# A change to a kernel

A Trainium2 kernel in raw Bass. Each change is traced through the code before it is run; then its result is given, and at the end why.

## The inputs

From the reference program:

~~~python
D_MODEL = 1024
BATCH = 1
SEQ = 512
DEPTH = 2
GRID_W = 64
CTX_LEN = 256
HEAD_DIM = 64
A_HEADS = 8
A_KV_HEADS = 2
C_HEADS = 8
C_KV_HEADS = 2
WINDOW = 128
BLOCK = 128
BRANCH_WIDTH = A_HEADS * HEAD_DIM
B_WIDTH = BRANCH_WIDTH
CONV_W = 3
N_BRANCH = 3
N_MOD = 6
ROPE_THETA = 10000.0
PEER_HEADS = 8
N_KEYS = 128
N_EXPERTS = N_KEYS * N_KEYS
PEER_TOPK = 16
PEER_QDIM = 256
PEER_BLOCK = 128
IN_COLS = (A_HEADS + 2 * A_KV_HEADS + C_HEADS + 2 * C_KV_HEADS) * HEAD_DIM + 3 * B_WIDTH + N_BRANCH * D_MODEL
DEEPNORM_ALPHA = (2 * DEPTH) ** 0.25
DEEPNORM_BETA = (8 * DEPTH) ** -0.25
LN_EPS = 1e-6
RMS_EPS = 1e-6
NEG_INF = -1e30
ATTN_SCALE = HEAD_DIM ** -0.5
kernel_name = 'hybrid_dit_gqa_conv_swa_peer'
_drawn_inputs = setup_inputs
def setup_inputs(seed: int = 0) -> dict:
    key = jax.random.key(seed)
    ks = jax.random.split(key, 21)
    L = DEPTH
    D = D_MODEL
    def nrm(k, shape, scale):
        return jax.random.normal(k, shape, jnp.float32) * scale
    return {
        'x': nrm(ks[0], (BATCH, SEQ, D), 1.0),
        'c': nrm(ks[1], (BATCH, D), 1.0),
        'ctx': nrm(ks[2], (BATCH, CTX_LEN, D), 1.0),
        'c_ctx': nrm(ks[3], (D,), 1.0),
        'w_mod': nrm(ks[4], (L, D, N_MOD * D), 0.5 * D ** -0.5),
        'b_mod': nrm(ks[5], (L, N_MOD * D), 0.02),
        'w_in': nrm(ks[6], (L, D, IN_COLS), D ** -0.5),
        'q_norm': 1.0 + nrm(ks[7], (L, HEAD_DIM), 0.02),
        'k_norm': 1.0 + nrm(ks[8], (L, HEAD_DIM), 0.02),
        'conv_w': nrm(ks[9], (L, CONV_W, B_WIDTH), CONV_W ** -0.5),
        'sink': nrm(ks[10], (L, C_HEADS), 0.5),
        'w_branch': nrm(ks[11], (L, N_BRANCH, BRANCH_WIDTH, D), DEEPNORM_BETA * BRANCH_WIDTH ** -0.5),
        'w_out': nrm(ks[12], (L, D, D), DEEPNORM_BETA * D ** -0.5),
        'ln1_g': 1.0 + nrm(ks[13], (L, D), 0.02),
        'ln1_b': nrm(ks[14], (L, D), 0.02),
        'w_pq': nrm(ks[15], (L, D, PEER_HEADS * PEER_QDIM), D ** -0.5),
        'sub_keys': nrm(ks[16], (L, PEER_HEADS, 2, N_KEYS, PEER_QDIM // 2), (PEER_QDIM // 2) ** -0.5),
        'u_tab': nrm(ks[17], (L, N_EXPERTS, D), D ** -0.5),
        'v_tab': nrm(ks[18], (L, N_EXPERTS, D), DEEPNORM_BETA * PEER_HEADS ** -0.5),
        'ln2_g': 1.0 + nrm(ks[19], (L, D), 0.02),
        'ln2_b': nrm(ks[20], (L, D), 0.02),
    }
def setup_inputs(seed=0):
    import zlib
    import numpy as np
    out = dict(_drawn_inputs(seed))
    spreads = {}
    factors = {'ctx': 8.0, 'c_ctx': 7.128, 'b_mod': 7.952, 'q_norm': 8.0, 'k_norm': 8.0, 'sink': 64.0}
    for name, (base, spread) in spreads.items():
        noise = np.random.default_rng([zlib.crc32(name.encode()), seed]).standard_normal(out[name].shape)
        drawn = base * np.exp(spread * noise) if base else spread * noise
        out[name] = __import__('jax').numpy.asarray(drawn.astype(out[name].dtype))
    for name, factor in factors.items():
        out[name] = (out[name] * factor).astype(out[name].dtype)
    return out
~~~

## The kernel

This version passes the check below. Parts that the changes do not touch are left out, as marked.

~~~python
from contextlib import ExitStack, contextmanager
import concourse.bass as bass
from concourse import mybir
P = 128
D = 1024
KD = D // P
LAYERS = 2
LAT, CTX = 4, 2
TILES = LAT + CTX
TOK = TILES * P
HD = 64
HEADS = 8
KV = 2
BW = HEADS * HD
BC = BW // P
QKV = 3 * BW
SCALE = HD ** -0.5
ALPHA = (2 * LAYERS) ** 0.25
EPS = 1e-6
# ... lines 20 to 28 left out
GR = 4
# ... lines 30 to 36 left out
ds = bass.ds
# ... lines 38 to 40 left out
    def inc(self, ins):
        ins.then_inc(self.sem, 1)
        self.k += 1
    def wait(self, alone=None):
        self.eng.wait_ge(self.sem, self.base + self.k)
        if alone is not None:
            self.eng.sem_inc(alone, 1)
    @contextmanager
    def loop(self, start, n, per):
        base, k = self.base, self.k
        with self.eng.Fori(start, start + n) as r:
            self.base, self.k = base + k + (r - start) * per, 0
            yield r
            assert self.k == per, ("increments of a round", self.k, "not", per)
        self.base, self.k = base, k + n * per
def hybrid_dit_peer(nc, x, ctx, cc, w_mod, b_mod, w_qkv, q_norm, k_norm, conv_w, sink, w_conv, w_gb,
                    w_out, ln1_g, ln1_b, w_pq, sub_keys, u_tab, v_tab, ln2_g, ln2_b, rope_c, rope_s,
                    out):
    with ExitStack() as stack:
        def sb(name, shape, dt=F32):
            return stack.enter_context(nc.sbuf_tensor(name, shape, dt))
        def sem(name):
            return stack.enter_context(nc.semaphore(name))
        x_all = sb("x_all", [P, TILES, D])
        ident = sb("ident", [P, P])
# ... lines 66 to 70 left out
        qn = sb("qn", [P, LAYERS, HD])
        kn = sb("kn", [P, LAYERS, HD])
        sinks = sb("sinks", [P, LAYERS, HEADS])
        nsink = sb("nsink", [P, LAYERS, HEADS])
        convw = sb("convw", [P, LAYERS, BC, 3])
# ... lines 76 to 78 left out
        ss = sb("ss", [P, 16])
        rstd = sb("rstd", [P, 16])
# ... lines 81 to 90 left out
        def region(kb, *shape):
            n = 1
            for s in shape:
                n *= s
            a0 = int(kb * 256)
            assert a0 + n <= AK * 256, (kb, shape)
            v = arena[:, a0:a0 + n]
            if len(shape) == 2:
                return v.rearrange("p (a b) -> p a b", b=shape[1])
            if len(shape) == 3:
                return v.rearrange("p (a b c) -> p a b c", b=shape[1], c=shape[2])
            return v
        xT = region(0, KD, TOK)
        wqkv = region(24, KD, QKV)
        rows1 = region(72, 4, D)
        xm = region(88, D)
        xTs = region(92, KD, P)
        qTa = region(96, BC, TOK)
        qTc = region(108, BC, TOK)
        kTa = region(120, KV, TOK)
        kTc = region(126, KV, 8 * P)
        va = region(134, TILES, P)
        vc = region(137, 8, P)
        pq_a = region(141, BW)
        pkv = region(143, BW)
        pq_c = region(145, BW)
        rt = region(147, BW)
        rq_a = region(149, BW)
        rq_c = region(151, BW)
        rk = region(153, BW)
# ... lines 121 to 123 left out
        qz = [region(72 + 4 * b, HEADS, P) for b in range(2)]
        pr = [region(80 + 3 * b, TILES * P) for b in range(2)]
# ... lines 126 to 135 stand in the diff
        mT = region(96, KD, TOK)
        wout = region(120, KD, D)
# ... lines 138 to 174 left out
        ps = stack.enter_context(nc.psum_tensor("ps", [P, 8 * BW], F32))
        def bank(b, lo=0, hi=BW):
            return ps[:, b * BW + lo:b * BW + hi]
# ... lines 178 to 183 left out
        s = {n: sem(n) for n in (
            "x_in small_in ident_made consts_made wqkv_in c_in c_sig c_silu bmod_in0 bmod_in1 wmod_in0 wmod_in1 "
# ... lines 186 to 192 stand in the diff
            "v_turn idx_staged f_read x_new x_out").split()}
        u_in = [sem(f"u_in{k}") for k in range(UR)]
        v_in = [sem(f"v_in{k}") for k in range(VR)]
        CREDIT = {"p_done": 2, "pta_done": 1, "ptb_done": 1, "pv_mm": 2, "y_done": 1, "yT_done": 1,
                  "m_evac": 2, "b_mm": 2, "dots_done": UR, "v_used": VR, "mod_done": 2, "mod_out0": 16, "mod_out1": 16,
# ... lines 198 to 211 stand in the diff
            for n in OWNER[who].split():
                if CREDIT[n]:
# ... lines 214 to 219 stand in the diff
        width = [TOK, LAT * P]
        live = [TILES, LAT]
        block = stack.enter_context(nc.Block())
        @block.sync
        def _(sp):
# ... lines 225 to 252 left out
            def mixer(l):
# ... lines 254 to 260 left out
                else:
                    sp.dma_start(x_all[:, 0:LAT, :], x.rearrange("o (t p) d -> p (o t) d", p=P)).then_inc(s["x_in"], 16)
                    sp.dma_start(x_all[:, LAT:TILES, :], ctx.rearrange("o (t p) d -> p (o t) d", p=P)).then_inc(s["x_in"], 16)
                    for dst, src in ((ropec[:], rope_c), (ropes[:], rope_s), (convw[:], conv_w)):
                        sp.dma_start(dst, src).then_inc(s["small_in"], 16)
                    for dst, src in ((qn, q_norm), (kn, k_norm), (sinks, sink)):
                        for ll in range(LAYERS):
                            sp.dma_start(dst[:, ll, :], row_of(src[ll:ll + 1, :])[:, 0, :]).then_inc(s["small_in"], 16)
# ... lines 269 to 286 stand in the diff
                n0 = n_tiles[l]
# ... lines 288 to 292 left out
                for j, src in enumerate((ln2_g, ln2_b)):
                    sp.dma_start(ln2[:, j, :], row_of(src[l:l + 1])[:, 0, :]).then_inc(s["ln2_in"], 16)
# ... lines 295 to 373 left out
        def _(pe):
# ... lines 375 to 377 left out
            def mm(o, lhsT, rhs, first=True, last=True):
                return nc.tensor.matmul(o, lhsT, rhs, start=first, stop=last, skip_group_check=True)
# ... lines 380 to 385 left out
            def modulation(l):
                pe.wait_ge(s["c_silu"], 1)
# ... lines 388 to 420 stand in the diff
                    hh = HEADS * u + h
# ... lines 422 to 434 left out
                first = 0 if lat and branch == 0 else 1 if lat else 4
# ... lines 436 to 441 stand in the diff
                        m = nc.tensor.transpose(bank(4 + j // 4, (j % 4) * P, (j % 4 + 1) * P),
                                                pr[h % 2][:, j * P:(j + 1) * P], ident[:])
                    m.then_inc(s["pt_mm"], 1)
                def values(h):
# ... lines 446 to 451 left out
                    for j in range(first, TILES):
# ... lines 453 to 456 left out
                        else:
# ... lines 458 to 485 stand in the diff
                    m = mm(bank(b), lhs(k), rhs[:, k, 0:LAT * P], k == 0, k == n - 1)
                if l == 0:
# ... lines 488 to 507 stand in the diff
                        b, i = e6 % 2, e6 % 3
                        pe.wait_ge(s[f"gbw_in{b}"], 16 * (12 * l + 3 * r + e6 // 2 + 1))
                        need(pe, "m_evac", e - 1)
                        over_tokens(l, 4 * b, lambda k: gbw[b][:, k, :], xT, KD).then_inc(s["g_mm"], 1)
                        over_tokens(l, 4 * b + 2, lambda k: gbw[b][:, KD + k, :], yT[i], BC).then_inc(s["b_mm"], 1)
            def project_out(l):
                pe.wait_ge(s["mT_done"], 24 * (l + 1))
                pe.wait_ge(s["wout_in"], 16 * (l + 1))
                for t in range(live[l]):
                    need(pe, "y_read", n_tiles[l] + t - 1)
# ... lines 518 to 580 left out
            def peer(l):
# ... lines 582 to 587 left out
                    tile(n0 + t)
# ... lines 589 to 601 stand in the diff
        @block.scalar
        def _(act):
            give_credits(act, "act")
            def copy(o, i, name):
# ... lines 606 to 639 stand in the diff
                    hh = HEADS * u + h
# ... lines 641 to 645 left out
                def evacuate(h):
                    hh = HEADS * u + h
                    act.wait_ge(s["pt_mm"], hh + 1)
                    need(act, "pv_mm", hh - 1)
                    copy(pts[h % 2][:, 4:6, :].rearrange("p a b -> p (a b)"), bank(5, 0, 2 * P), "ptb_done")
# ... lines 651 to 658 stand in the diff
                    act.wait_ge(s["es_in"], (u + 1) // 2)
# ... lines 660 to 666 stand in the diff
                        u = n_att[l] + 2 * t
# ... lines 668 to 678 stand in the diff
                        e = 24 * l + 6 * r + e6
# ... lines 680 to 684 left out
            def std(n):
                act.wait_ge(s["var_done"], n + 1)
                nc.scalar.activation(sd[:, 1:2], sd[:, 0:1], ACT.Sqrt).then_inc(s["std_done"], 1)
# ... lines 688 to 740 left out
            def peer(l):
# ... lines 742 to 747 left out
                    tile(n0 + t, norm0 + t - 1)
# ... lines 749 to 761 stand in the diff
                peer(l)
        @block.vector
        def _(dve):
# ... lines 765 to 776 left out
            def rope(o, q, t, n, dup):
                q4 = q.rearrange("p (h f) -> p h f", f=HD)
                r4 = rt[:, 0:n * HD].rearrange("p (h f) -> p h f", f=HD)
                c = ropec[:, ds(t, 1), :].to_broadcast([P, n, HD])
                q5 = q.rearrange("p (h a s f) -> p h a s f", a=2, s=2, f=16)
                r5 = rt[:, 0:n * HD].rearrange("p (h a s f) -> p h a s f", a=2, s=2, f=16)
                for half in range(2):
                    sn = ropes[:, ds(t, 1), :].rearrange("p o (a s f) -> p o a s f", a=2, s=2)[:, :, :, half, :]
                    ch.inc(v.tensor_tensor(r5[:, :, :, half, :], q5[:, :, :, 1 - half, :],
                                           sn.to_broadcast([P, n, 2, 16]), ALU.mult))
                ch.wait()
                ch.inc(v.tensor_tensor(q4, q4, c, ALU.mult))
                ch.wait()
                return q4, r4
            def norm(q, n, at, g):
                q3 = q.rearrange("p (h f) -> p h f", f=HD)
                ch.inc(v.tensor_tensor(q3, q3, rstd[:, at:at + n].rearrange("p (h o) -> p h o", o=1).to_broadcast([P, n, HD]), ALU.mult))
                ch.wait()
                ch.inc(v.tensor_tensor(q3, q3, g.rearrange("p (o f) -> p o f", o=1).to_broadcast([P, n, HD]), ALU.mult))
                ch.wait()
            def squares(q, n, at):
                r = rt[:, 0:n * HD]
                ch.inc(v.tensor_tensor(r, q, q, ALU.mult))
# ... lines 800 to 863 stand in the diff
                    dve.wait_ge(s["s_mm"], hh + 1)
# ... lines 865 to 875 left out
                def evacuate(h):
                    hh = HEADS * u + h
                    if first < 4:
                        dve.wait_ge(s["pt_mm"], hh + 1)
                        need(dve, "pv_mm", hh - 1)
                        v.tensor_copy(pts[h % 2][:, first:4, :].rearrange("p a b -> p (a b)"), bank(4, first * P, BW)
                                      ).then_inc(s["pta_done"], 1)
                    else:
                        dve.sem_inc(s["pta_done"], 1)
# ... lines 885 to 890 stand in the diff
                if branch == 1:
                    v.tensor_tensor(es[:], nm[:], sinks[:, l, :], ALU.add).then_inc(s["es_in"], 1)
# ... lines 893 to 899 left out
                v.tensor_tensor(ysb[branch].rearrange("p (h f) -> p h f", f=HD), bank(6).rearrange("p (h f) -> p h f", f=HD),
# ... lines 901 to 906 stand in the diff
                if l == 0:
# ... lines 908 to 913 stand in the diff
                need(dve, "qTc_done", TILES + LAT * l)
                for (lo, n, lat), per in zip(((0, LAT, True), (LAT, CTX, False))[:2 - l], pers):
                    with ch.loop(lo, n, per) as t:
# ... lines 917 to 946 stand in the diff
                    for e6 in range(6):
# ... lines 948 to 952 left out
                        branch = ps[:, (4 * b + 2) * BW:(4 * b + 2) * BW + w]
                        if i == 0:
                            v.tensor_tensor(o, sg[b][:, 0:w], branch, ALU.mult).then_inc(s["m_evac"], 1)
# ... lines 956 to 958 left out
                            v.tensor_tensor(mtmp[:, 0:w], sg[b][:, 0:w], branch, ALU.mult).then_inc(s["m_evac"], 1)
# ... lines 960 to 1155 left out
            for l in range(LAYERS):
# ... lines 1157 to 1164 left out
                    dve.wait_ge(s["x_in"], 32)
                    dve.wait_ge(s["small_in"], 16 * 9)
# ... lines 1167 to 1179 stand in the diff
def _rope_tables():
    import numpy as np
    quarter = HD // 4
    row = np.repeat(np.arange(LAT * P // 64), 64)
    col = np.tile(np.arange(64), LAT * P // 64)
# ... lines 1185 to 1194 left out
def kernel(x, c, ctx, c_ctx, w_mod, b_mod, w_in, q_norm, k_norm, conv_w, sink, w_branch, w_out, ln1_g, ln1_b,
# ... lines 1196 to 1202 left out
    L = LAYERS
# ... lines 1204 to 1214 left out
    branch = np.asarray(w_branch).reshape(L, 3, BC, P, KD, P).transpose(0, 4, 1, 3, 2, 5)
# ... lines 1216 to 1230 left out
~~~

## The check

Each version is built for the chip and then run in the instruction-level simulator with its race detector on. The run must end, and the outputs must be finite and agree with the reference within bounds. A version can fail by a data race, a semaphore race, a deadlock, NaN or inf, wrong values, a read of memory that it has not written, or a refusal by the build. The simulator fills memory that was never written with NaN and refuses most reads of bytes that still belong to an earlier tile. The race detector takes semaphore waits and drains, with what follows from them, as order. Queue order serves between TensorE's matmuls and transposes, except in the row-tile case below; on another engine it does not order a compute instruction's write after an earlier compute instruction's read, whatever the distance. It also counts as data races, when nothing orders them, two engines on one PSUM bank and 32-partition quadrant, reads included; two matmuls from different row tiles of one tiling mode into one bank and quadrant; and two Pool instructions in which different Q7 cores both read or both write the same 16 partitions, the cores being counted from each operand's start partition. A wait on an engine's compute instruction covers its earlier compute instructions. Most reads of SBUF or PSUM bytes last written under another tensor's name are refused, padding included.

## Change 1, to the kernel above

~~~diff
--- before.py
+++ after.py
@@ -126,10 +126,11 @@
         pts = [region(86 + 3 * b, TILES, P) for b in range(2)]
         ysb = [region(92 + 2 * b, BW) for b in range(2)]
         yT = [region(24 + 12 * b, BC, TOK) for b in range(3)]
-        wcv = [region(154 + 4 * b, KD, P) for b in range(4)]
-        zb = region(72, 772)
-        xbs = region(76, TOK)
-        ycv = region(79, TOK)
+        wcv = [region(158 + 4 * b, KD, P) for b in range(3)]
+        zb = region(141, 772)
+        xbs = region(145, TOK)
+        ycv = region(148, TOK)
+        cw = sb("cw", [P, 3])
         gbw = [region(60 + 6 * b, KD + BC, P) for b in range(2)]
         sg = [region(82 + 3 * b, TOK) for b in range(2)]
         mtmp = region(88, TOK)
@@ -186,7 +187,7 @@
             "mod_mm mod_done mod_out0 mod_out1 rows1_in xm_done xt_mm xts_done xt_copied qa_mm kv_mm qc_mm qa_sb kv_sb "
             "qc_sb ss_done sd_done rqa_done rk_done rqc_done ta_mm tk_mm tc_mm qTa_done kT_done qTc_done "
             "v_chain pads_done qz_done s_mm nm_done p_done pt_mm pta_done ptb_done pv_mm es_in es_done y_done yt_mm yT_done "
-            "wcv_in0 wcv_in1 wcv_in2 wcv_in3 cv_used xb_mm gc_mm gb_mm xbs_done cv_done yb_done "
+            "wcv_in0 wcv_in1 wcv_in2 xb_mm gc_mm gb_mm xbs_done zb_done yb_done "
             "gbw_in0 gbw_in1 g_mm b_mm sg_done m_evac mT_done wout_in rows2_in y_mm var_done std_done y_read x_mid "
             "wpq_in keys_in ln2_in prow_in g2_in hn_done ht_mm hT_done q_mm q_copied qT_mm qT_copied sc_mm sc_copied "
             "top_done exp_done idx_done gate_done dots_done gelu_done coef_done diag_done v_used pool_turn "
@@ -198,14 +199,14 @@
                   "mod_mm": 2, "xts_done": 1, "xt_mm": 1, "xt_copied": 1, "qa_sb": 1, "kv_sb": 1, "qc_sb": 1,
                   "qa_mm": 1, "kv_mm": 1, "qc_mm": 1, "rqa_done": 1, "rk_done": 1, "rqc_done": 1,
                   "ta_mm": 1, "tk_mm": 1, "tc_mm": 1, "qTa_done": 1, "kT_done": 1, "qTc_done": 1,
-                  "y_read": 2, "cv_done": 1, "hT_done": 1, "ht_mm": 1, "q_mm": 1, "q_copied": 1, "qT_mm": 1,
+                  "y_read": 2, "yb_done": 1, "hT_done": 1, "ht_mm": 1, "q_mm": 1, "q_copied": 1, "qT_mm": 1,
                   "qT_copied": 1, "sc_mm": 1, "sc_copied": 1, "top_done": 1, "idx_done": 1, "f_read": 1,
                   "idx_staged": 0, "x_new": 1, "hn_done": 1, "exp_done": 1, "yt_mm": 1, "gate_done": 1}
         OWNER = {
             "pe": "pv_mm b_mm v_used mod_mm xt_mm qa_mm kv_mm qc_mm ta_mm tk_mm tc_mm ht_mm q_mm qT_mm sc_mm yt_mm",
             "act": "p_done ptb_done yT_done xts_done qa_sb kv_sb qc_sb qTa_done kT_done qTc_done hT_done q_copied "
                    "qT_copied sc_copied exp_done",
-            "dve": "pta_done y_done m_evac dots_done mod_done xt_copied rqa_done rk_done rqc_done y_read cv_done "
+            "dve": "pta_done y_done m_evac dots_done mod_done xt_copied rqa_done rk_done rqc_done y_read yb_done "
                    "top_done idx_done f_read x_new hn_done gate_done",
             "sp": "mod_out0 mod_out1"}
         def give_credits(eng, who):
@@ -214,6 +215,19 @@
                     eng.sem_inc(s[n], CREDIT[n])
         def need(eng, name, n):
             eng.wait_ge(s[name], n + CREDIT.get(name, 0))
+        assert LAT == BC
+        CV = ("xb_mm", "gc_mm", "gb_mm")
+        CV_READ = ("xbs_done", "zb_done", "yb_done")
+        CV_SLOTS = 5
+        LAST_SLOT = 2 * HEADS - 1
+        cv_parts = [2, 1]
+        cv_before = [0, 2 * BC]
+        def cv_step(l, slot):
+            if slot == 2 * CV_SLOTS:
+                return None
+            kind, i = divmod(slot - (slot > 2 * CV_SLOTS), CV_SLOTS)
+            return (kind, *(((0, 0, 3), (0, 3, 6), (0, 6, 8), (1, 0, 4), (1, 4, 8)),
+                            ((0, 0, 2), (0, 2, 4), (0, 4, 6), (0, 6, 7), (0, 7, 8)))[l][i])
         MOD_HEADS = 5
         n_att = [HEADS * 0, 12]
         n_tiles = [0, TILES]
@@ -269,18 +283,18 @@
                     modulation(l)
                     mod_rows(l)
                     sp.dma_start(wqkv, w_qkv[l]).then_inc(s["wqkv_in"], 16)
-                need(sp, "yT_done", n_att[l] + 2 * live[l])
-                for e in range(3 * BC):
-                    if e >= 4:
-                        sp.wait_ge(s["cv_used"], 3 * BC * l + e - 3)
-                    sp.dma_start(wcv[e % 4], w_conv[l, e]).then_inc(s[f"wcv_in{e % 4}"], 16)
-                sp.dma_start(wout, w_out[l]).then_inc(s["wout_in"], 16)
+                for c in range(BC):
+                    for j in range(3):
+                        if c:
+                            sp.wait_ge(s[CV[j]], cv_before[l] + cv_parts[l] * c)
+                        sp.dma_start(wcv[j], w_conv[l, 3 * c + j]).then_inc(s[f"wcv_in{j}"], 16)
                 with sp.Fori(0, 12) as r:
                     for b in range(2):
                         need(sp, "b_mm", 24 * l + 2 * r + b - 1)
                         sp.dma_start(gbw[b], w_gb[l, ds(2 * r + b, 1)].rearrange("o p k n -> p (o k) n")
                                      ).then_inc(s[f"gbw_in{b}"], 16)
-                sp.wait_ge(s["cv_used"], 3 * BC * (l + 1))
+                need(sp, "yT_done", n_att[l] + 2 * live[l])
+                sp.dma_start(wout, w_out[l]).then_inc(s["wout_in"], 16)
                 for j, src in enumerate((mod_row(l, 0, G1), mod_row(l, 1, G1), row_of(ln1_g[l:l + 1]), row_of(ln1_b[l:l + 1]))):
                     sp.dma_start(rows2[:, j, :], src[:, 0, :]).then_inc(s["rows2_in"], 16)
             def peer(l):
@@ -388,33 +402,53 @@
                 with pe.Fori(0, MODS // 2) as r:
                     for b in range(2):
                         mod_block(l, r, b)
-            def project(l, lo, n, with_q):
-                with pe.Fori(lo, lo + n) as t:
-                    i = TILES * l + t
-                    pe.wait_ge(s["xm_done"], i + 1)
-                    need(pe, "xts_done", i)
+            def turn_x(l, t):
+                i = TILES * l + t
+                pe.wait_ge(s["xm_done"], i + 1)
+                need(pe, "xts_done", i)
+                for k in range(KD):
+                    m = nc.tensor.transpose(bank(0, k * P, (k + 1) * P), xm[:, k * P:(k + 1) * P], ident[:])
+                m.then_inc(s["xt_mm"], 1)
+            def turn_qk(l, t, src, done, b, name, copied):
+                i = TILES * l + t
+                need(pe, done, i + 1)
+                need(pe, copied, i)
+                for k in range(BC):
+                    m = nc.tensor.transpose(bank(b, k * P, (k + 1) * P), src[:, k * P:(k + 1) * P], ident[:])
+                m.then_inc(s[name], 1)
+            def turn_q(l, t):
+                turn_qk(l, t, rq_a, "rqa_done", 5, "ta_mm", "qTa_done")
+                turn_qk(l, t, rq_c, "rqc_done", 6, "tc_mm", "qTc_done")
+            def project_tile(l, t, with_q, q_before, x_after):
+                i = TILES * l + t
+                def product(b, name, copied):
+                    need(pe, copied, i)
                     for k in range(KD):
-                        m = nc.tensor.transpose(bank(0, k * P, (k + 1) * P), xm[:, k * P:(k + 1) * P], ident[:])
-                    m.then_inc(s["xt_mm"], 1)
-                    need(pe, "xts_done", i + 1)
-                    pe.wait_ge(s["wqkv_in"], 16 * (l + 1))
-                    for b, name, copied in ((1, "kv_mm", "kv_sb"), (0, "qa_mm", "qa_sb"), (2, "qc_mm", "qc_sb")):
-                        if b != 1 and not with_q:
-                            continue
-                        need(pe, copied, i)
-                        for k in range(KD):
-                            m = mm(bank(2 + b), xTs[:, k, :], wqkv[:, k, b * BW:(b + 1) * BW], k == 0, k == KD - 1)
-                        m.then_inc(s[name], 1)
-                    for src, done, b, name, copied in ((rk, "rk_done", 7, "tk_mm", "kT_done"), (rq_a, "rqa_done", 5, "ta_mm", "qTa_done"),
-                                                       (rq_c, "rqc_done", 6, "tc_mm", "qTc_done")):
-                        if b != 7 and not with_q:
-                            continue
-                        need(pe, done, i + 1)
-                        need(pe, copied, i)
-                        for k in range(BC):
-                            m = nc.tensor.transpose(bank(b, k * P, (k + 1) * P), src[:, k * P:(k + 1) * P], ident[:])
-                        m.then_inc(s[name], 1)
-            def attend(u, t, branch, lat, yt_before):
+                        m = mm(bank(2 + b), xTs[:, k, :], wqkv[:, k, b * BW:(b + 1) * BW], k == 0, k == KD - 1)
+                    m.then_inc(s[name], 1)
+                need(pe, "xts_done", i + 1)
+                product(1, "kv_mm", "kv_sb")
+                if q_before:
+                    turn_q(l, t - 1)
+                if x_after:
+                    turn_x(l, t + 1)
+                if with_q:
+                    product(0, "qa_mm", "qa_sb")
+                    product(2, "qc_mm", "qc_sb")
+                turn_qk(l, t, rk, "rk_done", 7, "tk_mm", "kT_done")
+            def project(l):
+                turn_x(l, 0)
+                pe.wait_ge(s["wqkv_in"], 16 * (l + 1))
+                project_tile(l, 0, True, False, True)
+                with pe.Fori(1, live[l] - (l == 0)) as t:
+                    project_tile(l, t, True, True, True)
+                if l == 0:
+                    project_tile(l, TILES - 1, True, True, False)
+                    turn_q(l, TILES - 1)
+                else:
+                    project_tile(l, LAT, False, True, True)
+                    project_tile(l, LAT + 1, False, False, False)
+            def attend(l, u, t, branch, lat, yt_before):
                 kT, v = (kTa, va) if branch == 0 else (kTc, vc)
                 local = lat and branch == 1
                 def scores(h):
@@ -436,6 +470,8 @@
                 def turn_p(h):
                     hh = HEADS * u + h
                     need(pe, "p_done", hh + 1)
+                    if h == 0:
+                        need(pe, "yT_done", u)
                     need(pe, "pta_done", hh)
                     need(pe, "ptb_done", hh)
                     for j in range(first, TILES):
@@ -458,28 +494,52 @@
                             vj = v[:, j + 2, g * HD:(g + 1) * HD]
                         m = mm(bank(6, h * HD, (h + 1) * HD), pts[h % 2][:, j, :], vj, j == first, j == TILES - 1)
                     m.then_inc(s["pv_mm"], 1)
+                if lat:
+                    convolve(l, t, HEADS * branch)
                 pe.wait_ge(s["qz_done"], u + 1)
                 for h in range(HEADS + 2):
                     if h < HEADS:
                         scores(h)
-                    if h == 2 and yt_before:
+                    if h == 0 and yt_before:
                         turn_y(u - 1, 1 - branch)
+                    if lat and 0 < h < HEADS and HEADS * branch + h < LAST_SLOT:
+                        convolve(l, t, HEADS * branch + h)
                     if h >= 2:
                         values(h - 2)
                     if 1 <= h <= HEADS:
                         turn_p(h - 1)
+                if lat and branch == 1:
+                    convolve(l, t, LAST_SLOT)
             def turn_y(u, branch):
                 need(pe, "y_done", u + 1)
                 need(pe, "yT_done", u)
                 for k in range(BC):
-                    m = nc.tensor.transpose(bank(7, k * P, (k + 1) * P), ysb[branch][:, k * P:(k + 1) * P], ident[:])
+                    m = nc.tensor.transpose(bank(4, k * P, (k + 1) * P), ysb[branch][:, k * P:(k + 1) * P], ident[:])
                 m.then_inc(s["yt_mm"], 1)
+            def convolve(l, c, slot):
+                step = cv_step(l, slot)
+                if step is None:
+                    return
+                kind, part, k0, k1 = step
+                if k0 == 0:
+                    if kind == 0 and part == 0:
+                        need(pe, "yb_done", cv_before[l] + cv_parts[l] * c)
+                    elif part == 0:
+                        need(pe, CV_READ[kind - 1], cv_before[l] + cv_parts[l] * (c + 1))
+                    else:
+                        need(pe, CV_READ[kind], cv_before[l] + cv_parts[l] * c + 1)
+                    pe.wait_ge(s[f"wcv_in{kind}"], 16 * (BC * l + c + 1))
+                at = (slice(0, LAT * P), slice(LAT * P, TOK))[part]
+                for k in range(k0, k1):
+                    m = mm(bank(7, 0, at.stop - at.start), wcv[kind][:, k, :], xT[:, k, at], k == 0, k == KD - 1)
+                if k1 == KD:
+                    m.then_inc(s[CV[kind]], 1)
             def attention(l):
                 for lo, n, lat in ((0, LAT, True), (LAT, CTX, False))[:2 - l]:
                     with pe.Fori(lo, lo + n) as t:
                         u = n_att[l] + 2 * t
-                        attend(u, t, 0, lat, False)
-                        attend(u + 1, t, 1, lat, True)
+                        attend(l, u, t, 0, lat, False)
+                        attend(l, u + 1, t, 1, lat, True)
                         turn_y(u + 1, 1)
             def over_tokens(l, b, lhs, rhs, n):
                 for k in range(n):
@@ -488,20 +548,9 @@
                     for k in range(n):
                         m = mm(bank(b + 1, 0, CTX * P), lhs(k), rhs[:, k, LAT * P:TOK], k == 0, k == n - 1)
                 return m
-            def convolution(l):
-                for c in range(BC):
-                    if c or l:
-                        need(pe, "cv_done", BC * l + c)
-                    for j, name in enumerate(("xb_mm", "gc_mm", "gb_mm")):
-                        e = 3 * c + j
-                        pe.wait_ge(s[f"wcv_in{e % 4}"], 16 * (3 * l + e // 4 + 1))
-                        m = over_tokens(l, 2 * j, lambda k: wcv[e % 4][:, k, :], xT, KD)
-                        m.then_inc(s[name], 1)
-                        pe.wait_ge(s[name], BC * l + c + 1)
-                        pe.sem_inc(s["cv_used"], 1)
             def merge(l):
-                need(pe, "cv_done", BC * (l + 1))
-                pe.wait_ge(s["yb_done"], BC * (l + 1))
+                need(pe, "yb_done", cv_before[l] + cv_parts[l] * BC)
+                need(pe, "yT_done", n_att[l] + 2 * live[l])
                 with pe.Fori(0, 4) as r:
                     for e6 in range(6):
                         e = 24 * l + 6 * r + e6
@@ -589,13 +638,8 @@
                 tile(n0 + live[l] - 1, True, l == 0)
             modulation(0)
             for l in range(LAYERS):
-                if l == 0:
-                    project(l, 0, TILES, True)
-                else:
-                    project(l, 0, LAT, True)
-                    project(l, LAT, CTX, False)
+                project(l)
                 attention(l)
-                convolution(l)
                 merge(l)
                 project_out(l)
                 peer(l)
@@ -606,34 +650,52 @@
                 nc.scalar.copy(o, i).then_inc(s[name], 1)
             act.wait_ge(s["c_in"], 16)
             nc.scalar.activation(csig[:], ccol[:], ACT.Sigmoid).then_inc(s["c_sig"], 1)
-            def project(l, lo, n, with_q):
-                with act.Fori(lo, lo + n) as t:
-                    i = TILES * l + t
-                    need(act, "xt_mm", i + 1)
-                    need(act, "xt_copied", i)
-                    need(act, "kv_mm", i)
-                    if with_q:
-                        need(act, "qa_mm", i)
-                        need(act, "qc_mm", i)
-                    copy(xTs.rearrange("p a b -> p (a b)"), ps[:, 0:D], "xts_done")
-                    for src, dst, m, done, name in ((3, pkv, "kv_mm", "rk_done", "kv_sb"), (2, pq_a, "qa_mm", "rqa_done", "qa_sb"),
-                                                    (4, pq_c, "qc_mm", "rqc_done", "qc_sb")):
-                        if src != 3 and not with_q:
-                            continue
-                        need(act, m, i + 1)
-                        need(act, done, i)
-                        copy(dst, bank(src), name)
-                    act.wait_ge(s["ss_done"], i + 1)
-                    nc.scalar.activation(rstd[:, 0:10], ss[:, 0:10], ACT.Sqrt).then_inc(s["sd_done"], 1)
-                    need(act, "tk_mm", i + 1)
-                    col = lambda b: ds(b * P, P)
-                    kv = bank(7).rearrange("p (g c) -> p g c", g=4)
-                    nc.scalar.copy(kTa[:, :, col(t)], kv[:, 0:2, :])
-                    copy(kTc[:, :, col(t + 1 + t // LAT)], kv[:, 2:4, :], "kT_done")
-                    if with_q:
-                        for b, dst, m, name in ((5, qTa, "ta_mm", "qTa_done"), (6, qTc, "tc_mm", "qTc_done")):
-                            need(act, m, i + 1)
-                            copy(dst[:, :, col(t)], bank(b).rearrange("p (g c) -> p g c", g=4), name)
+            def copy_x(l, t):
+                i = TILES * l + t
+                need(act, "xt_mm", i + 1)
+                need(act, "xt_copied", i)
+                need(act, "kv_mm", i)
+                q = TILES + LAT if isinstance(t, int) and l == 1 and t > LAT else i
+                need(act, "qa_mm", q)
+                need(act, "qc_mm", q)
+                copy(xTs.rearrange("p a b -> p (a b)"), ps[:, 0:D], "xts_done")
+            def copy_q(l, t):
+                i = TILES * l + t
+                for b, dst, m, name in ((5, qTa, "ta_mm", "qTa_done"), (6, qTc, "tc_mm", "qTc_done")):
+                    need(act, m, i + 1)
+                    copy(dst[:, :, ds(t * P, P)], bank(b).rearrange("p (g c) -> p g c", g=4), name)
+            def project_tile(l, t, with_q, q_before, x_after):
+                i = TILES * l + t
+                def evacuate(src, dst, m, done, name):
+                    need(act, m, i + 1)
+                    need(act, done, i)
+                    copy(dst, bank(src), name)
+                evacuate(3, pkv, "kv_mm", "rk_done", "kv_sb")
+                if q_before:
+                    copy_q(l, t - 1)
+                if with_q:
+                    evacuate(2, pq_a, "qa_mm", "rqa_done", "qa_sb")
+                act.wait_ge(s["ss_done"], i + 1)
+                nc.scalar.activation(rstd[:, 0:10], ss[:, 0:10], ACT.Sqrt).then_inc(s["sd_done"], 1)
+                if with_q:
+                    evacuate(4, pq_c, "qc_mm", "rqc_done", "qc_sb")
+                if x_after:
+                    copy_x(l, t + 1)
+                need(act, "tk_mm", i + 1)
+                kv = bank(7).rearrange("p (g c) -> p g c", g=4)
+                nc.scalar.copy(kTa[:, :, ds(t * P, P)], kv[:, 0:2, :])
+                copy(kTc[:, :, ds((t + 1 + t // LAT) * P, P)], kv[:, 2:4, :], "kT_done")
+            def project(l):
+                copy_x(l, 0)
+                project_tile(l, 0, True, False, True)
+                with act.Fori(1, live[l] - (l == 0)) as t:
+                    project_tile(l, t, True, True, True)
+                if l == 0:
+                    project_tile(l, TILES - 1, True, True, False)
+                    copy_q(l, TILES - 1)
+                else:
+                    project_tile(l, LAT, False, True, True)
+                    project_tile(l, LAT + 1, False, False, False)
             def attend(u, t, branch, lat, l, yt_before):
                 first = 0 if lat and branch == 0 else 1 if lat else 4
                 def exp(h):
@@ -651,8 +713,10 @@
                 for h in range(HEADS + 1):
                     if h < HEADS:
                         exp(h)
-                    if h == 3 and yt_before:
+                    if h == 0 and yt_before:
                         evacuate_y(u - 1, t, 1 - branch)
+                    if lat and h < HEADS:
+                        convolve(l, t, HEADS * branch + h)
                     if h >= 1:
                         evacuate(h - 1)
                 if branch == 1:
@@ -660,7 +724,13 @@
                     nc.scalar.activation(es[:], es[:], ACT.Exp).then_inc(s["es_done"], 1)
             def evacuate_y(u, t, branch):
                 need(act, "yt_mm", u + 1)
-                copy(yT[2 * branch][:, :, ds(t * P, P)], bank(7).rearrange("p (a b) -> p a b", b=P), "yT_done")
+                copy(yT[2 * branch][:, :, ds(t * P, P)], bank(4).rearrange("p (a b) -> p a b", b=P), "yT_done")
+            def convolve(l, c, slot):
+                kind, part, _, k1 = cv_step(l, slot) or (3, 0, 0, 0)
+                if kind == 0 and k1 == KD:
+                    need(act, "xb_mm", cv_before[l] + cv_parts[l] * c + part + 1)
+                    at = (slice(0, LAT * P), slice(LAT * P, TOK))[part]
+                    copy(xbs[:, at], bank(7, 0, at.stop - at.start), "xbs_done")
             def attention(l):
                 for lo, n, lat in ((0, LAT, True), (LAT, CTX, False))[:2 - l]:
                     with act.Fori(lo, lo + n) as t:
@@ -668,11 +738,6 @@
                         attend(u, t, 0, lat, l, False)
                         attend(u + 1, t, 1, lat, l, True)
                         evacuate_y(u + 1, t, 1)
-            def convolution(l):
-                for c in range(BC):
-                    act.wait_ge(s["xb_mm"], BC * l + c + 1)
-                    need(act, "cv_done", BC * l + c)
-                    copy(xbs[:, 0:width[l]], ps[:, 0:width[l]], "xbs_done")
             def merge(l):
                 with act.Fori(0, 4) as r:
                     for e6 in range(6):
@@ -749,13 +814,8 @@
                 tile(n0 + live[l] - 1, norm0 + live[l] - 2, True)
                 std(norm0 + live[l] - 1)
             for l in range(LAYERS):
-                if l == 0:
-                    project(l, 0, TILES, True)
-                else:
-                    project(l, 0, LAT, True)
-                    project(l, LAT, CTX, False)
+                project(l)
                 attention(l)
-                convolution(l)
                 merge(l)
                 with act.Fori(0, live[l]) as t:
                     std(2 * n_tiles[l] + t)
@@ -800,64 +860,81 @@
                 ch.wait()
                 ch.inc(v.tensor_reduce(ss[:, at:at + n], r.rearrange("p (h f) -> p h f", f=HD), AX, ALU.add))
                 ch.wait()
-            def project(l, lo, n, with_q, per):
-                with ch.loop(lo, n, per) as t:
-                    i = TILES * l + t
-                    need(dve, "xt_mm", i)
-                    xt = x_all[:, ds(t, 1), :].rearrange("p o d -> p (o d)")
-                    row = lambda j: rows1[:, ds(2 * (t // LAT) + j, 1), :].rearrange("p o d -> p (o d)")
-                    ch.inc(v.scalar_tensor_tensor(out=xm, in0=row(0), scalar=1.0, in1=xt, op0=ALU.add, op1=ALU.mult))
-                    ch.wait()
-                    v.tensor_tensor(xm, xm, row(1), ALU.add).then_inc(s["xm_done"], 1)
-                    need(dve, "xts_done", i + 1)
-                    v.tensor_copy(xT[:, :, ds(t * P, P)], xTs).then_inc(s["xt_copied"], 1)
-                    need(dve, "kv_sb", i + 1)
-                    squares(pkv[:, 0:P], KV, HEADS)
-                    if with_q:
-                        need(dve, "qa_sb", i + 1)
-                        squares(pq_a, HEADS, 0)
-                    v.tensor_scalar(ss[:, 0:10], ss[:, 0:10], 1.0 / HD, EPS, ALU.mult, ALU.add).then_inc(s["ss_done"], 1)
-                    ch.inc(v.tensor_copy(va[:, ds(t, 1), :].rearrange("p o d -> p (o d)"), pkv[:, P:2 * P]))
-                    ch.inc(v.tensor_copy(vc[:, ds(t + 1 + t // LAT, 1), :].rearrange("p o d -> p (o d)"), pkv[:, 3 * P:4 * P]))
-                    dve.wait_ge(s["sd_done"], i + 1)
-                    ch.inc(v.reciprocal(rstd[:, 0:10], rstd[:, 0:10]))
-                    ch.wait()
-                    need(dve, "tk_mm", i)
-                    norm(pkv[:, 0:P], KV, HEADS, kn[:, l, :])
-                    twice = lambda o: o.rearrange("p (g r f) -> p g r f", r=2, f=HD)
-                    for part in range(2):
-                        q4, r4 = rope(rk, pkv[:, 2 * part * P:(2 * part + 1) * P], t, KV, 2)
-                        for r in range(2):
-                            last = v.tensor_tensor(twice(rk[:, 2 * part * P:2 * (part + 1) * P])[:, :, r, :], q4, r4, ALU.add)
-                            if (part, r) == (1, 1):
-                                last.then_inc(s["rk_done"], 1)
-                            else:
-                                ch.inc(last)
-                        if part == 0:
-                            ch.wait()
-                    need(dve, "rk_done", i + 1)
-                    if with_q:
-                        need(dve, "ta_mm", i)
-                        norm(pq_a, HEADS, 0, qn[:, l, :])
-                        q4, r4 = rope(rq_a, pq_a, t, HEADS, 1)
-                        v.tensor_tensor(rq_a.rearrange("p (h f) -> p h f", f=HD), q4, r4, ALU.add).then_inc(s["rqa_done"], 1)
-                        need(dve, "rqa_done", i + 1)
-                        need(dve, "qc_sb", i + 1)
-                        need(dve, "tc_mm", i)
-                        q4, r4 = rope(rq_c, pq_c, t, HEADS, 1)
-                        v.tensor_tensor(rq_c.rearrange("p (h f) -> p h f", f=HD), q4, r4, ALU.add).then_inc(s["rqc_done"], 1)
-                        need(dve, "rqc_done", i + 1)
+            def modulate(l, t):
+                need(dve, "xt_mm", TILES * l + t)
+                xt = x_all[:, ds(t, 1), :].rearrange("p o d -> p (o d)")
+                row = lambda j: rows1[:, ds(2 * (t // LAT) + j, 1), :].rearrange("p o d -> p (o d)")
+                ch.inc(v.scalar_tensor_tensor(out=xm, in0=row(0), scalar=1.0, in1=xt, op0=ALU.add, op1=ALU.mult))
+                ch.wait()
+                v.tensor_tensor(xm, xm, row(1), ALU.add).then_inc(s["xm_done"], 1)
+            def project_tile(l, t, with_q, x_after):
+                i = TILES * l + t
+                need(dve, "xts_done", i + 1)
+                v.tensor_copy(xT[:, :, ds(t * P, P)], xTs).then_inc(s["xt_copied"], 1)
+                if x_after:
+                    modulate(l, t + 1)
+                need(dve, "kv_sb", i + 1)
+                squares(pkv[:, 0:P], KV, HEADS)
+                if with_q:
+                    need(dve, "qa_sb", i + 1)
+                    squares(pq_a, HEADS, 0)
+                v.tensor_scalar(ss[:, 0:10], ss[:, 0:10], 1.0 / HD, EPS, ALU.mult, ALU.add).then_inc(s["ss_done"], 1)
+                ch.inc(v.tensor_copy(va[:, ds(t, 1), :].rearrange("p o d -> p (o d)"), pkv[:, P:2 * P]))
+                ch.inc(v.tensor_copy(vc[:, ds(t + 1 + t // LAT, 1), :].rearrange("p o d -> p (o d)"), pkv[:, 3 * P:4 * P]))
+                dve.wait_ge(s["sd_done"], i + 1)
+                ch.inc(v.reciprocal(rstd[:, 0:10], rstd[:, 0:10]))
+                ch.wait()
+                need(dve, "tk_mm", i)
+                norm(pkv[:, 0:P], KV, HEADS, kn[:, l, :])
+                twice = lambda o: o.rearrange("p (g r f) -> p g r f", r=2, f=HD)
+                for part in range(2):
+                    q4, r4 = rope(rk, pkv[:, 2 * part * P:(2 * part + 1) * P], t, KV, 2)
+                    for r in range(2):
+                        last = v.tensor_tensor(twice(rk[:, 2 * part * P:2 * (part + 1) * P])[:, :, r, :], q4, r4, ALU.add)
+                        if (part, r) == (1, 1):
+                            last.then_inc(s["rk_done"], 1)
+                        else:
+                            ch.inc(last)
+                    if part == 0:
+                        ch.wait()
+                need(dve, "rk_done", i + 1)
+                if with_q:
+                    need(dve, "ta_mm", i)
+                    norm(pq_a, HEADS, 0, qn[:, l, :])
+                    q4, r4 = rope(rq_a, pq_a, t, HEADS, 1)
+                    v.tensor_tensor(rq_a.rearrange("p (h f) -> p h f", f=HD), q4, r4, ALU.add).then_inc(s["rqa_done"], 1)
+                    need(dve, "rqa_done", i + 1)
+                    need(dve, "qc_sb", i + 1)
+                    need(dve, "tc_mm", i)
+                    q4, r4 = rope(rq_c, pq_c, t, HEADS, 1)
+                    v.tensor_tensor(rq_c.rearrange("p (h f) -> p h f", f=HD), q4, r4, ALU.add).then_inc(s["rqc_done"], 1)
+                    need(dve, "rqc_done", i + 1)
+            def project(l):
+                modulate(l, 0)
+                project_tile(l, 0, True, True)
+                n = live[l] - (l == 0)
+                with ch.loop(1, n - 1, PROJECT_CHAIN) as t:
+                    project_tile(l, t, True, True)
+                if l == 0:
+                    project_tile(l, TILES - 1, True, False)
+                else:
+                    project_tile(l, LAT, False, True)
+                    project_tile(l, LAT + 1, False, False)
+            PROJECT_CHAIN = 27
             def attend(u, t, branch, lat, l):
                 first = 0 if lat and branch == 0 else 1 if lat else 4
-                qT = (qTa, qTc)[branch]
-                for half in range(2):
-                    rows = slice(64 * half, 64 * half + 64)
-                    o = qz[branch][rows].rearrange("p (c two) n -> p c two n", two=2)[:, :, half, :]
-                    m = v.tensor_copy(o, qT[rows, :, ds(t * P, P)])
-                    if half == 0:
-                        ch.inc(m)
-                ch.wait()
-                m.then_inc(s["qz_done"], 1)
+                def spread_q(branch):
+                    qT = (qTa, qTc)[branch]
+                    for half in range(2):
+                        rows = slice(64 * half, 64 * half + 64)
+                        o = qz[branch][rows].rearrange("p (c two) n -> p c two n", two=2)[:, :, half, :]
+                        m = v.tensor_copy(o, qT[rows, :, ds(t * P, P)])
+                        if half == 0:
+                            ch.inc(m)
+                            ch.wait()
+                    m.then_inc(s["qz_done"], 1)
+                if branch == 0:
+                    spread_q(0)
                 def maximum(h):
                     hh = HEADS * u + h
                     o = 2 * BW * (h % 2)
@@ -885,6 +962,10 @@
                 for h in range(HEADS + 1):
                     if h < HEADS:
                         maximum(h)
+                        if branch == 0 and h == HEADS // 2:
+                            spread_q(1)
+                        if lat and HEADS * branch + h < LAST_SLOT:
+                            convolve(l, t, HEADS * branch + h)
                     if h >= 1:
                         evacuate(h - 1)
                 need(dve, "p_done", HEADS * (u + 1))
@@ -901,6 +982,9 @@
                                 rec[:].rearrange("p (h o) -> p h o", o=1).to_broadcast([P, HEADS, HD]), ALU.mult
                                 ).then_inc(s["y_done"], 1)
                 need(dve, "y_done", u + 1)
+                if lat and branch == 1:
+                    convolve(l, t, LAST_SLOT)
+            ATTENTION_CHAIN = ((36, 21), (33,))
             def attention(l, pers):
                 if l == 0:
                     dve.wait_ge(s["small_in"], 16 * 9)
@@ -908,6 +992,7 @@
                     ch.inc(v.tensor_scalar(nsink[:], sinks[:], -1.0, None, ALU.mult))
                 for b in range(2):
                     ch.inc(v.memset(qz[b], 0.0))
+                ch.inc(v.memset(zb, 0.0))
                 ch.wait()
                 need(dve, "kT_done", TILES * (l + 1))
                 need(dve, "qTa_done", TILES + LAT * l)
@@ -917,30 +1002,39 @@
                         u = n_att[l] + 2 * t
                         attend(u, t, 0, lat, l)
                         attend(u + 1, t, 1, lat, l)
-            def convolution(l):
-                w = width[l]
-                ch.inc(v.memset(zb, 0.0))
-                ch.wait()
-                parts = [(1, 0, LAT * P), (515, LAT * P, CTX * P)][:2 - l]
-                for c in range(BC):
-                    dve.wait_ge(s["xbs_done"], BC * l + c + 1)
-                    dve.wait_ge(s["gc_mm"], BC * l + c + 1)
-                    for z0, x0, n in parts:
-                        ch.inc(v.tensor_tensor(zb[:, z0:z0 + n], xbs[:, x0:x0 + n], ps[:, 2 * BW + x0:2 * BW + x0 + n], ALU.mult))
+            def convolve(l, c, slot):
+                if slot == 0:
+                    ch.inc(v.tensor_copy(cw[:], convw[:, l, ds(c, 1), :].rearrange("p o k -> p (o k)")))
+                at = (slice(0, LAT * P), slice(LAT * P, TOK))
+                z0 = (1, 515)
+                n = (LAT * P, CTX * P)
+                def tap(part, j):
                     ch.wait()
-                    for z0, x0, n in parts:
-                        ch.inc(v.tensor_scalar(ycv[:, x0:x0 + n], zb[:, z0 - 1:z0 - 1 + n], convw[:, l, c, 0:1], None, ALU.mult))
-                    ch.wait()
-                    for tap in (1, 2):
-                        for z0, x0, n in parts:
-                            ch.inc(v.scalar_tensor_tensor(out=ycv[:, x0:x0 + n], in0=zb[:, z0 - 1 + tap:z0 - 1 + tap + n],
-                                                          scalar=convw[:, l, c, tap:tap + 1], in1=ycv[:, x0:x0 + n],
-                                                          op0=ALU.mult, op1=ALU.add))
+                    z = zb[:, z0[part] - 1 + j:z0[part] - 1 + j + n[part]]
+                    o = ycv[:, at[part]]
+                    if j == 0:
+                        ch.inc(v.tensor_scalar(o, z, cw[:, 0:1], None, ALU.mult))
+                    else:
+                        ch.inc(v.scalar_tensor_tensor(out=o, in0=z, scalar=cw[:, j:j + 1], in1=o, op0=ALU.mult, op1=ALU.add))
+                for part in range(cv_parts[l]):
+                    start = 3 * CV_SLOTS - 6 if l or part else CV_SLOTS + 2
+                    if 0 <= slot - start - 1 < 3:
+                        if slot - start - 1 == 0:
+                            need(dve, "zb_done", cv_before[l] + cv_parts[l] * c + part + 1)
+                        tap(part, slot - start - 1)
+                kind, part, _, k1 = cv_step(l, slot) or (3, 0, 0, 0)
+                if k1 == KD and kind in (1, 2):
+                    done = cv_before[l] + cv_parts[l] * c + part + 1
+                    need(dve, CV[kind], done)
+                    y = bank(7, 0, n[part])
+                    if kind == 1:
+                        need(dve, "xbs_done", done)
+                        v.tensor_tensor(zb[:, z0[part]:z0[part] + n[part]], xbs[:, at[part]], y, ALU.mult
+                                        ).then_inc(s["zb_done"], 1)
+                    else:
                         ch.wait()
-                    dve.wait_ge(s["gb_mm"], BC * l + c + 1)
-                    v.tensor_tensor(yT[1][:, c, 0:w], ycv[:, 0:w], ps[:, 4 * BW:4 * BW + w], ALU.mult).then_inc(s["cv_done"], 1)
-                    need(dve, "cv_done", BC * l + c + 1)
-                    dve.sem_inc(s["yb_done"], 1)
+                        v.tensor_tensor(yT[1][:, ds(c, 1), at[part]].rearrange("p o n -> p (o n)"), ycv[:, at[part]], y, ALU.mult
+                                        ).then_inc(s["yb_done"], 1)
             def merge(l, per):
                 w = width[l]
                 with ch.loop(0, 4, per) as r:
@@ -1167,13 +1261,8 @@
                 ch.wait()
                 need(dve, "mod_mm", MODS * (l + 1))
                 dve.wait_ge(s["rows1_in"], 64 * (l + 1))
-                if l == 0:
-                    project(l, 0, TILES, True, 27)
-                else:
-                    project(l, 0, LAT, True, 27)
-                    project(l, LAT, CTX, False, 17)
-                attention(l, (29, 21))
-                convolution(l)
+                project(l)
+                attention(l, ATTENTION_CHAIN[l])
                 merge(l, 0)
                 out_norm(l, 14)
                 peer(l, 217)
~~~

### Trace

1. The hunks in order.
 - Regions: `wcv` becomes three buffers at 158 to 170; `zb` moves to 141, `xbs` to 145, `ycv` to 148; new tensor `cw`.
 - Semaphores: `wcv_in3`, `cv_used`, `cv_done` go; `zb_done` comes; `yb_done` gets credit 1 from dve.
 - Helpers: `cv_step`, `cv_parts`, `cv_before`, slots 0 to 15.
 - SP: `wcv` loads lose the `yT_done` wait; `wout` is loaded after the `gbw` loop behind `need(sp, "yT_done", ...)`; the `cv_used` wait goes.
 - PE: projection software-pipelined; `turn_y` moves from bank 7 to bank 4; `convolve` uses bank 7 inside attention; `merge` waits on `yb_done` and `yT_done`.
 - ACT: projection pipelined; `evacuate_y` reads bank 4; `convolve` copies bank 7 to `xbs`.
 - DVE: `modulate` one tile ahead; `spread_q(1)` in mid-branch; `convolve` with `zb`, `ycv`, `cw`; chain counts 36, 21, 33.

2. Spaces. `wcv` ends at 158 + 12 = 170, where the old four buffers ended (154 + 16). `zb` is 772 x 4 = 3088 bytes, 141 to 144.02; `xbs` 145 to 148; `ycv` 148 to 151. These overlie `pq_a`, `pkv`, `pq_c`, `rt`, `rq_a`. `cw` is 12 bytes. The arena name is unchanged.

3. Does `ch.inc(v.memset(zb, 0.0))` meet a pending access of `pq_a` or `pkv`? ACT's copies there were awaited by `need(dve, "kv_sb", i + 1)` and `qa_sb`. DVE's own reads end under `need(dve, "rk_done", i + 1)` and `rqc_done`. Closed. PE's reads of `rq_a` under `ycv`: DVE waits for `qTa_done` at TILES + LAT*l before any tap, and ACT's copy follows `ta_mm`. Closed as well.

4. Slot table. Layer 0: slots 0 to 4 are xb (part 0 in slots 0, 1, 2; part 1 in 3, 4), 5 to 9 gc, 10 nothing, 11 to 15 gb. Each part runs k from 0 to 8 without a gap. Layer 1: part 0 alone over five slots. Slot 7 of layer 0 ends gc part 0 and slot 9 part 1. Taps of part 0 start at slot 8 (start 7), those of part 1 at slot 10 (start 9); in layer 1 start is 9. gb part 0 ends at slot 13. Part 1's taps occupy slots 10 to 12, before it. Consistent.

5. Chain counts. Per lat trip: 1 `cw` copy, 3 taps per part, so 7 in layer 0 and 4 in layer 1. The old per-trip count was 29, giving 36 and 33. `spread_q` still increments once per branch. Context trips keep 21. Agrees.

6. Projection, PE against `xTs`. Tile t: `turn_x(t+1)` writes banks 0 and 1 after `need(pe, "xts_done", t+1)`, so ACT has read them. ACT's `copy_x(t+1)` waits for `kv_mm`, `qa_mm` and `qc_mm` of tile t before it overwrites `xTs`, and for `xt_copied`. For t = 5 in layer 1, q = 10, since tile 4 has no q products. Closed.

7. Bank 7 at the handover from projection to attention. The last use in projection is `turn_qk(l, t, rk, "rk_done", 7, "tk_mm", "kT_done")`, read by ACT: `nc.scalar.copy(kTa...)` and `copy(kTc..., "kT_done")`. PE's wait there is `need(pe, copied, i)`, which covers the previous tile's copy only.
 The next bank 7 write by PE is the first `convolve`. The diff places
 `if lat: convolve(l, t, HEADS * branch)`
 in front of `pe.wait_ge(s["qz_done"], u + 1)`. Does anything make PE wait for the last tile's `kT_done` before it?

8. Layer 1, t = 0, slot 0. PE issues `project_tile(1, 5, False, False, False)`; its last instructions are the four transposes into bank 7 with `tk_mm`. `attention(1)` then enters the Fori. `convolve` has kind 0, part 0, k0 = 0: `need(pe, "yb_done", cv_before[1] + 0)` asks for 8 + 1, reached in layer 0. `pe.wait_ge(s["wcv_in0"], 16 * 5)` is met by a DMA that waits for no `kT_done` in the printed lines. Then matmuls of k = 0 and 1 write bank 7, columns 0 to 511.
 ACT meanwhile waits for `tk_mm` 12 and reads bank 7 twice. Nothing orders those reads before the matmuls.

9. Layer 0, t = 0. After `tk_mm` for tile 5 comes `turn_q(0, 5)`. It waits for `rqa_done` 6 and `rqc_done` 6 on DVE, and `qTa_done`, `qTc_done` of tile 4. DVE's path to `rqc_done` 6 waits on `qc_sb` 6, which ACT signals before its `kT` copies, and on `ta_mm`, `tc_mm` of tile 5's predecessor. No link to the last `kT_done`. `yb_done` 0 is met by the credit, and `wcv_in0` by the first load. So the pair is unordered here too.

10. Is the order carried by DVE? `need(dve, "kT_done", TILES * (l + 1))` stands before the first `spread_q`, so `qz_done` does imply it. But PE awaits `qz_done` after slot 0, not before. The lines left out inside PE's `attend` sit in `scores` and in `values`; no printed wait helps. The Trainium skill's page on PSUM says that a TensorE write and a ScalarE read of one bank and quadrant at once is a collision, whatever the addresses, and that the bank should be guarded by semaphore. Found: an unguarded pair.

11. Bank 4 for `turn_y`: PE writes it after `pta_done` of the previous branch's last head (awaited by its `values`), and `turn_p(0)` awaits `yT_done` u before rewriting bank 4. Closed.

12. `wout` covers 120 to 152 and so `ycv` at 148 to 151. Layer 0: DVE's last `yb_done` precedes the context tiles' `y_done`, so `yT_done` implies it. Layer 1, t = 3: DVE signals `y_done`, then runs slot 15, which reads `ycv`. PE's `turn_y`, ACT's copy and `yT_done` 12 + 8 need `y_done`, not `yb_done`. SP's `gbw` waits on `b_mm` do order it: the loads for r = 1 onward need merge products, and PE's `merge` starts with `need(pe, "yb_done", ...)`. SP passes the 24 loads before `wout`, so this suspicion closes.

13. Forecast. Steps 7 to 10 give two engines on bank 7 with no order, in both layers, on every schedule. It stands before any value can be compared; damaged keys would be a later result. The detector should name ACT's `kT` copies against PE's slot 0 matmuls.

Verdict before the run: it fails with a data race (chance of passing: 6 in 100).

### Result

The version failed with a data race.

~~~text
PsumBankConflict: PSUM bank conflict (core 0): PE WRITE(ps) and the earlier Activation READ(ps) both use PSUM bank 7, partitions 0-31, and nothing orders them: the earlier instruction is Activation instruction #53 and engine PE is only synchronized with Activation instructions through #51.
Prior Instruction I-7579 : ACT TensorCopy out=[dt.float32@arena_set+33152:[[43520, 128], [1024, 2], [1, 128]]] in=[dt.float32@ps_set+3840:[[4096, 128], [1, 256]]]  update:S[kT_done]++1
Current Instruction I-1798 :  PE Matmult wait:S[wcv_in0]>=R[PE_tmp_1795] out=[dt.float32@ps_set+3584:[[4096, 128], [1, 512]]] in=[dt.float32@arena_set:[[43520, 128], [1, 512]], dt.float32@arena_set+40448:[[43520, 128], [1, 128]]] start_tensor_calc=True stop_tensor_calc=False tile_size=(128, 128) tile_position=(0, 0) 
~~~

## Trying a fix

Steps 7 to 10 found it: PE's `wcv_in0` matmul is `convolve` slot 0, and Activation #53, with `kT_done`, is a `kT` copy from bank 7. PE is synchronized only through #51. It needs the last tile's `kT_done`, once per layer, before the first slot.

~~~diff
--- before.py
+++ after.py
@@ -536,4 +536,5 @@
                     m.then_inc(s[CV[kind]], 1)
             def attention(l):
+                need(pe, "kT_done", TILES * (l + 1))
                 for lo, n, lat in ((0, LAT, True), (LAT, CTX, False))[:2 - l]:
                     with pe.Fori(lo, lo + n) as t:
~~~

The wait asks for 6 and 12 tile copies plus the credit, exactly the counts ACT reaches, so both bank 7 reads precede slot 0 in each layer. ACT needs only `tk_mm` and earlier PE and DVE work for them, so no cycle arises. No increment, chain count or space changes. The later bank 7 handovers inside attention are guarded by `xbs_done`, `zb_done` and `yb_done`. The remaining risk is a hidden fault, such as the early `wcv` loads over regions left out. Chance of passing: 80 in 100.

The patched version passed the check.

The run confirms the cause: with PE's wait for `kT_done`, both copies precede slot 0, and the check passes (the patched version was not run on a chip). The patch cures the fault and keeps the whole change; only the overlap of slot 0 with the last tile's `kT` copies goes. Placing `convolve(l, t, HEADS * branch)` after PE's `qz_done` wait would also order the pair, but would put slot 0 of every latent tile behind DVE's `spread_q(0)` for that tile. Slot 8 would gain no new wait: PE has by then waited for `p_done` of head 7, which follows DVE's `maximum(7)` and so `spread_q(1)`. The run showed no fault from the early `wcv` loads.

## Why change 1 failed

The rule is that accesses by two engines to one PSUM bank and 32-partition quadrant must be ordered by semaphore, whatever addresses in it they touch; the Trainium skill's PSUM page gives it. It adds that the hardware does not arbitrate such a collision and that wrong data can result, so a run on a chip can go wrong too (not run). Before the change, PE's next write to bank 7 came behind `qz_done`, which DVE gives only after its own wait for the layer's `kT_done`.

The trace in hindsight. Steps 7 to 10 decided it and hold, with step 10 explaining why `qz_done` comes too late for slot 0. Step 9 is the layer 0 case: its link through `qc_sb` 6 and DVE's `rqc_done` fits the last Activation instruction that the message calls synchronized. Step 8's layer 1 case was not reached by the failing run; the added wait covers it too. Step 10 noted left-out lines inside PE's `attend`; the message settles that none of them helps. Step 11 cites `values`, whose first lines are left out, but `need(pe, "y_done", u + 1)` in `turn_y` already orders the bank 4 reads. The closings in steps 3, 4, 5, 6, 11 and 12 agree with the patched version's pass in the simulator.

To carry over. When work is moved ahead of an existing wait and takes over a PSUM bank, check that the issuing engine has waited, directly or through a signal that implies it, for the last evacuation of that bank, including the one left by the previous phase's final tile.
